# A change to a kernel

A Trainium2 kernel in Tile. Each change is traced through the code before it is run; then its result is given, and at the end why.

## The inputs

From the reference program:

~~~python
D_MODEL = 1024
BATCH = 1
SEQ = 256
DEPTH = 1
N_MIXERS = 2
EPS = 1e-6
ATT_Q_HEADS = 16
ATT_KV_HEADS = 4
ATT_GROUP = ATT_Q_HEADS // ATT_KV_HEADS
ATT_HEAD_DIM = 64
WINDOW = 128
ATT_BLOCK = 128
REL_BUCKETS = 32
REL_MAX_DIST = 128
RET_HEADS = 4
RET_QK_DIM = D_MODEL // RET_HEADS
RET_V_DIM = 2 * RET_QK_DIM
RET_CHUNK = 128
ROPE_BASE = 10000.0
FFN_HIDDEN = -(-8 * D_MODEL // (3 * 256)) * 256
DEPTH_2 = 2
GRID_W = 64
CTX_LEN = 256
LN_EPS = 1e-5
HEAD_DIM = 64
N_HEADS_A = D_MODEL // (2 * HEAD_DIM)
V_DIM = 2 * HEAD_DIM
QK_W = N_HEADS_A * 2 * HEAD_DIM
V_W = N_HEADS_A * V_DIM
ATTN_OUT = V_W
ATTN_SCALE = HEAD_DIM ** -0.5
Q_BLOCK = 128
ROPE_AXIS_PAIRS = HEAD_DIM // 4
CHUNK = 128
SGU_GROUPS = 4
SGU_W = D_MODEL // 2
SGU_GC = SGU_W // SGU_GROUPS
AB_IN = 2 * QK_W + V_W + 2 * SGU_W
AB_OUT = ATTN_OUT + SGU_W
AB_SPLITS = [QK_W, 2 * QK_W, 2 * QK_W + V_W, 2 * QK_W + V_W + SGU_W]
POOL_WINDOWS = (2, 4, 8, 16)
N_POOL_GROUPS = len(POOL_WINDOWS)
P_HEADS = 8
def setup_inputs(seed=0):
    out = dict(first_inputs(seed))
    for name, value in second_inputs(seed + 1).items():
        if name != "x":
            out[name + "_2"] = value
    return out
def setup_inputs(seed=0):
    import zlib
    import numpy as np
    out = dict(_drawn_inputs(seed))
    spreads = {}
    factors = {'att_sink': 64.0,
     'mix_norm_pre': 3.535,
     'mix_norm_post': 2.702,
     'ffn_norm_post': 3.246,
     'ada_b_2': 2.995,
     'diff_lam_2': 5.476,
     'diff_norm_g_2': 23.652,
     'sgu_ln_g_2': 22.225,
     'sgu_ln_b_2': 45.488,
     'sgu_b_2': 7.431,
     'pool_scale_2': 4.878}
    for name, (base, spread) in spreads.items():
        noise = np.random.default_rng([zlib.crc32(name.encode()), seed]).standard_normal(out[name].shape)
        drawn = base * np.exp(spread * noise) if base else spread * noise
        out[name] = __import__('jax').numpy.asarray(drawn.astype(out[name].dtype))
    for name, factor in factors.items():
        out[name] = (out[name] * factor).astype(out[name].dtype)
    return out
~~~

## The kernel

This version passes the check below. Parts that the changes do not touch are left out, as marked.

~~~python
import math
from contextlib import ExitStack
import numpy as np
import concourse.bass as bass
import concourse.tile as tile
from concourse import mybir
from concourse._compat import with_exitstack
F32 = mybir.dt.float32
F32R = mybir.dt.float32r
F16 = mybir.dt.float16
I32 = mybir.dt.int32
U32 = mybir.dt.uint32
AF = mybir.ActivationFunctionType
OP = mybir.AluOpType
AX = mybir.AxisListType.X
P = 128
D = 1024
KD = 8
NTOK = 256
FFT = 22
EPS = 1e-6
LN_EPS = 1e-5
ALPHA = 4.0 ** 0.25
LAM_INIT = 0.8 - 0.6 * math.exp(-0.3 * 0)
NEG = -3.0e38
GSC = 16384.0
PAIRS = [(a, 16 // (a + 1)) for a in range(16)]
NCAND = sum(n for _, n in PAIRS)
C_MPRE, C_MPOST, C_FPRE, C_FPOST = 0, 8, 16, 24
# ... lines 30 to 36 stand in the diff
class _Weights:
    def __init__(self, plan, load, split):
        self.plan, self.load, self.split = plan, load, split
        self.raw, self.parts = {}, {}
        self.loaded = self.done = self.used = 0
    def load_to(self, n):
        while self.loaded < min(n, len(self.plan)):
            self.raw[self.loaded] = self.load(self.plan[self.loaded][1])
            self.loaded += 1
    def split_to(self, n):
        while self.done < min(n, len(self.plan)):
            self.load_to(self.done + 1)
            r = self.raw.pop(self.done)
            self.parts[self.done] = self.split(r, self.plan[self.done][2])
            self.done += 1
            self.load_to(self.done + LOOK)
    def ahead(self, n):
        self.split_to(self.used + n)
    def use(self, key, look=LOOK):
        assert self.plan[self.used][0] == key, (self.plan[self.used][0], key)
        self.split_to(self.used + 1 + look)
        w = self.parts.pop(self.used)
# ... lines 59 to 66 stand in the diff
    for g in AB_ORDER:
        p += [(("ab", g, k), t["ab_in"][g, k], "pool" if g == AB_ORDER[-1] else None) for k in range(4)]
    p += [(("abo", k), t["ab_out"][k], BIG[AB_OUT_ORDER.index(k) % 2] if k in AB_OUT_ORDER[-TAIL:] else None) for k in AB_OUT_ORDER]
    for li in range(2):
        if li == 1:
            p += [(("pi", k), t["pool_in"][k], "pool" if k == 0 else None) for k in range(8)]
            p += [(("pg", k), t["pool_grp"][k], "big") for k in range(2)]
            p += [(("po", k), t["pool_out"][k], BIG[k % 2] if k >= 8 - TAIL else None) for k in range(8)]
        p += [(("wn", li, k), t["wn"][li, k], "pool" if k == 0 else None) for k in range(8)]
        p += [(("wq", li, g), t["wq"][li, g - 8], "pool" if g in Q_POOL else None) for g in range(8, 16)]
# ... lines 77 to 84 left out
O_TAIL = 2
BIG = ("big", "big")
AB_PUMPS = (1,) * 7 + (0,)
KEEP = 2
ADA_AT = 36
AB_ORDER = (2, 0, 6, 7, 3, 4, 5, 1)
# ... lines 91 to 95 left out
def tile_two_blocks(ctx: ExitStack, tc: tile.TileContext, t: dict, taps=None):
# ... lines 97 to 99 left out
    const = ctx.enter_context(tc.tile_pool(name="const", bufs=1))
# ... lines 101 to 103 left out
    p_lo = ctx.enter_context(tc.tile_pool(name="lo", bufs=3))
    p_h = ctx.enter_context(tc.tile_pool(name="hT", bufs=1))
    p_big = ctx.enter_context(tc.tile_pool(name="big", bufs=7))
    p_s1 = ctx.enter_context(tc.tile_pool(name="s1", bufs=5))
# ... lines 108 to 110 left out
    ps_mm = ctx.enter_context(tc.tile_pool(name="mm", bufs=8, space=bass.MemoryType.PSUM))
    p_dr = ctx.enter_context(tc.tile_pool(name="dr", bufs=1, space=bass.MemoryType.DRAM))
    ctx.enter_context(tc.manual_schedule())
    adma = nc.scalar.dma_start
    vec, act, pool, pe, dma = nc.vector, nc.scalar, nc.gpsimd, nc.tensor, nc.sync.dma_start
    def tap(name, src, view=None):
        if name in taps:
            dma(out=taps[name] if view is None else view(taps[name]), in_=src)
    def tap_acc(name, acc):
        if name in taps:
            for i in range(4):
                y = s1(512)
                vec.tensor_copy(out=y, in_=acc[i])
                tap(name, y, lambda a, i=i: a[i // 2 * P:i // 2 * P + P, i % 2 * 512:i % 2 * 512 + 512])
    def mm(shape):
        n = int(np.prod(shape[1:]))
        v = ps_mm.tile([P, 512], F32, tag="mm", name="mm")[:, 0:n]
        return v.rearrange("p (a b) -> p a b", b=shape[2]) if len(shape) == 3 else v
# ... lines 129 to 131 left out
    def s1(n=256, dt=F32):
        return p_s1.tile([P, 512], dt, tag="s1", name="s1")[:, 0:n]
# ... lines 134 to 137 left out
    def big(dt=F32):
        return p_big.tile([P, 4096], dt, tag="big", name="big")
    def big_T(dt, n=16):
        b = big(dt).rearrange("p (k n) -> p k n", n=NTOK)
# ... lines 142 to 147 left out
    def load(src):
        r = p_raw.tile([P, 1024], F32, tag="raw", name="raw")
        dma(out=r, in_=src)
        return r
    def hilo(src, hi, lo, eng=None):
        act.activation(out=hi, in_=src, func=AF.Copy)
        (eng or vec).tensor_tensor(out=lo, in0=src, in1=hi.bitcast(F32), op=OP.subtract)
    spare = []
    def split(r, eng):
        if eng and "big" in eng:
            if not spare:
                b = big(F32R).rearrange("p (z c) -> p z c", z=4)
                spare.extend([(b[:, 0], b[:, 1]), (b[:, 2], b[:, 3])])
            hi, lo = spare.pop(0)
        else:
            hi = p_hi.tile([P, 1024], F32R, tag="hi", name="hi")
            lo = p_lo.tile([P, 1024], F32R, tag="lo", name="lo")
        hilo(r, hi, lo, pool if eng and "pool" in eng else vec)
        return hi, lo
    W = _Weights(_plan(t), load, split)
    def mm3(out, parts):
        n = len(parts)
        for i, (sh, sl, mh, ml) in enumerate(parts):
# ... lines 171 to 173 left out
    def gemm_t(out, w, hT):
        wh, wl = [x.rearrange("p (k c) -> p k c", c=P) for x in w]
        mm3(out, [(wh[:, k, :], wl[:, k, :], hT[0][:, k, :], hT[1][:, k, :]) for k in range(KD)])
    def gemm_n(acc, sT, w, first, last, halves=(0, 1)):
        (sh, sl), (wh, wl) = sT, w
        cs = [slice(c * 512, c * 512 + 512) for c in range(2)]
        for hf in halves:
            o = acc[hf * 2:hf * 2 + 2]
            tk = slice(hf * P, hf * P + P)
            for c in range(2):
                pe.matmul(o[c], lhsT=sh[:, tk], rhs=wh[:, cs[c]], start=first, stop=False)
# ... lines 185 to 192 left out
    def gemm_rows(acc, sTs, keys, first=True, pumps=0, tail=2):
        n = len(sTs)
        for k in range(n - tail):
            gemm_n(acc, sTs[k], W.use(keys[k], ramp(n - k, tail)), first and k == 0, False)
            pump(pumps)
        return [(sTs[k], W.use(keys[k], ramp(n - k, tail))) for k in range(n - tail, n)]
    def gemm_tail(acc, tail, hf):
        tk = slice(hf * P, hf * P + P)
        for c in range(2):
            cs = slice(c * 512, c * 512 + 512)
            for i, ((sh, sl), (wh, wl)) in enumerate(tail):
# ... lines 204 to 209 left out
    def fill(budget):
        credit[0] = min(credit[0] + budget, 4.0) if fill_q else 0.0
        while fill_q and credit[0] > 0:
            c, f = fill_q.pop(0)
            f()
            credit[0] -= c
    def fill_all():
        while fill_q:
            fill_q.pop(0)[1]()
    pending = []
    def pump(n):
        while n > 0 and pending:
            try:
                next(pending[0])
                n -= 1
            except StopIteration:
                pending.pop(0)
    def drain():
        pump(10 ** 6)
    mods = [const.tile([P, 48], F32, name=f"mod{i}") for i in range(4)]
    def ada(w, row, mod, bcol, chunks, group=8, loaded=None, also=None):
        chunks = list(chunks)
        nxt = None if loaded else load(w[chunks[0]])
        for i, j in enumerate(chunks):
            if loaded:
                r = loaded[i]
            else:
                r = nxt
                if i + 1 < len(chunks):
                    nxt = load(w[chunks[i + 1]])
            todo = [(r, row, mod)]
            if also:
                todo.insert(0, (also[2], *also[:2]))
            for o, c, m in todo:
                vec.scalar_tensor_tensor(out=o, in0=r, scalar=1.0, in1=c, op0=OP.mult, op1=OP.mult,
                                         accum_out=m[:, j:j + 1])
                if m is not mod:
                    yield
            if j % group == group - 1:
                s = slice(j - group + 1, j + 1)
# ... lines 250 to 255 stand in the diff
    def row_of(col8):
        b = mm([P, P])[0:8, :]
        pe.transpose(b, col8, ident)
        o = s1(P)[0:8, :]
        act.activation(out=o, in_=b, func=AF.Copy)
        d = p_dr.tile([8, P], F32, tag="row", name="row")
        dma(out=d, in_=o)
        return row_dma(d[:, :].rearrange("a b -> (a b)").unsqueeze(0))
    def row_pe(col8):
        out = t4()
        for q in range(2):
            b = mm([P, 4, P])
            for i in range(4):
                pe.matmul(b[:, i, :], lhsT=col8[:, q * 4 + i:q * 4 + i + 1].to_broadcast([P, P]), rhs=ident,
                          start=True, stop=True)
            act.activation(out=out[:, q * 512:q * 512 + 512], in_=b.rearrange("p a b -> p (a b)"), func=AF.Copy)
        return out
    def row_dma(src):
        r = t4()
        dma(out=r, in_=src.partition_broadcast(P))
# ... lines 276 to 278 left out
        vec.tensor_tensor(out=o, in0=a, in1=b, op=OP.mult)
        return o
    def fold(sc, sh, g=None, b=None):
        s = c8()
        if g is None:
            vec.tensor_scalar(out=s, in0=sc, scalar1=1.0, scalar2=None, op0=OP.add)
            return s, sh
        vec.scalar_tensor_tensor(out=s, in0=sc, scalar=1.0, in1=g, op0=OP.add, op1=OP.mult)
# ... lines 287 to 289 left out
        vec.scalar_tensor_tensor(out=o, in0=sc, scalar=1.0, in1=b, op0=OP.add, op1=OP.mult)
        vec.tensor_tensor(out=o, in0=o, in1=sh, op=OP.add)
        return s, o
    def ln_fold(li, mod):
        o = li * 16
        return fold(mod[:, 32:40], mod[:, 24:32], cols[:, C_LNG + o:C_LNG + o + 8], cols[:, C_LNB + o:C_LNB + o + 8])
    def T_banks(qs=range(4)):
        return {q: mm([P, 2, NTOK]) for q in qs}
    def T_half(bs, src, hf):
        for q, b in bs.items():
            for i in range(2):
                dc = q * 2 + i
                pe.transpose(b[:, i, hf * P:hf * P + P], src[:, hf, dc * P:dc * P + P], ident)
    def T_out(bs, sc, sh, dst, tapname=None, on_vec=(1, 3)):
        for q, b in bs.items():
            f = s1(512).rearrange("p (a b) -> p a b", b=NTOK)
            for i in range(2):
                dc = q * 2 + i
                a, o = sc[:, dc:dc + 1], sh[:, dc:dc + 1]
                if q in on_vec:
                    vec.tensor_scalar(out=f[:, i, :], in0=b[:, i, :], scalar1=a, scalar2=o, op0=OP.mult, op1=OP.add)
# ... lines 311 to 315 left out
    def T_part(bs, fs, q, hf, sc, sh, dst, e1, e2, e3):
        f, tk = fs[q].rearrange("p (a b) -> p a b", b=NTOK), slice(hf * P, hf * P + P)
        for i in range(2):
            a, o = sc[:, q * 2 + i:q * 2 + i + 1], sh[:, q * 2 + i:q * 2 + i + 1]
            if e1 is act:
                act.activation(out=f[:, i, tk], in_=bs[q][:, i, tk], func=AF.Identity, scale=a, bias=o)
            elif e1:
                e1.tensor_scalar(out=f[:, i, tk], in0=bs[q][:, i, tk], scalar1=a, scalar2=o, op0=OP.mult, op1=OP.add)
        hi, lo = [d[:, 2 * q:2 * q + 2, tk] for d in dst]
        if e2:
            e2.activation(out=hi, in_=f[:, :, tk], func=AF.Copy)
        if e3:
            e3.tensor_tensor(out=lo, in0=f[:, :, tk], in1=hi.bitcast(F32), op=OP.subtract)
    def rsqrt(out, var, eps, mul=1.0):
        n = out.shape[-1]
        v = sm(n)
        vec.tensor_scalar(out=v, in0=var, scalar1=mul, scalar2=eps, op0=OP.mult, op1=OP.add)
        pool.tensor_tensor(out=out, in0=v, in1=mhalf[:, 0:n], op=OP.pow)
    def rms_scale(chunks):
        ss = sm(2)
        for i in range(2):
            act.activation(out=s1(512), in_=chunks[i], func=AF.Square, scale=D ** -0.5, accum_out=ss[:, i:i + 1])
        v = sm(1)
        vec.scalar_tensor_tensor(out=v, in0=ss[:, 0:1], scalar=EPS, in1=ss[:, 1:2], op0=OP.add, op1=OP.add)
# ... lines 340 to 342 left out
    def rms_mul(src, dst, hf, r):
        c, d = [chunks_of(z)[hf * 2:hf * 2 + 2] for z in (src, dst)]
        act.activation(out=d[0], in_=c[0], func=AF.Copy, scale=r)
        vec.tensor_scalar(out=d[1], in0=c[1], scalar1=r, scalar2=None, op0=OP.mult)
    def rms_half(src, dst, hf):
        rms_mul(src, dst, hf, rms_scale(chunks_of(src)[hf * 2:hf * 2 + 2]))
    def rms_rows(acc, row, hf):
        r = rms_scale(acc[hf * 2:hf * 2 + 2])
        y = [s1(512) for _ in range(2)]
# ... lines 352 to 354 left out
    def rms_residual(yr, X, hf):
        y, r = yr
        for i, x in enumerate(chunks_of(X)[hf * 2:hf * 2 + 2]):
            vec.scalar_tensor_tensor(out=x, in0=y[i], scalar=r, in1=x, op0=OP.mult, op1=OP.add)
# ... lines 359 to 365 left out
        vec.bn_aggr(out=mv, in_=st_[:, 0:k, :])
# ... lines 367 to 369 left out
    def ln_acc(acc, grow, X, i, stats):
        x, c = chunks_of(X)[i], i % 2
        tmp = s1(512)
        vec.tensor_tensor(out=tmp, in0=acc[i], in1=grow[:, c * 512:c * 512 + 512], op=OP.mult)
        vec.scalar_tensor_tensor(out=x, in0=x, scalar=ALPHA, in1=tmp, op0=OP.mult, op1=OP.add)
        vec.bn_stats(out=stats[:, c, :], in_=x)
    def ln_scale(stats):
        mv, r = sm(2), sm(1)
        vec.bn_aggr(out=mv, in_=stats)
# ... lines 379 to 382 left out
        vec.scalar_tensor_tensor(out=nb, in0=mu, scalar=-1.0, in1=r, op0=OP.mult, op1=OP.mult)
        return r, nb
    def ln_norm(X, n, i, rn, eng):
        x, o, (r, nb) = chunks_of(X)[i], chunks_of(n)[i], rn
        if eng is act:
            act.activation(out=o, in_=x, func=AF.Identity, scale=r, bias=nb)
        else:
            eng.tensor_scalar(out=o, in0=x, scalar1=r, scalar2=nb, op0=OP.mult, op1=OP.add)
    def new_stats():
        return p_c8.tile([P, 2, 6], F32, tag="st", name="st")
    def T_last(bs, fs, out):
        for q, e in ((0, (act, None, None)), (1, (vec, None, None)), (0, (None, act, vec)), (1, (None, act, None)),
                     (3, (vec, None, None)), (1, (None, None, vec)), (2, (act, act, vec)), (3, (None, act, vec))):
            T_part(bs, fs, q, 1, *out, *e)
    def T_room():
        b = big()
        return [b[:, 512 * q:512 * q + 512] for q in range(4)]
    def ln_last(acc, tail, grow, X, n, lgrow, lbrow, store):
        st_ = [new_stats() for _ in range(2)]
        xc, nn = chunks_of(X), chunks_of(n)
        def aff(i, eng, part):
            row = (lgrow, lbrow)[part][:, i % 2 * 512:i % 2 * 512 + 512]
            eng.tensor_tensor(out=xc[i], in0=(nn, xc)[part][i], in1=row, op=(OP.mult, OP.add)[part])
            if part:
# ... lines 407 to 424 left out
        for i in (2, 3):
            s = slice(i % 2 * 512, i % 2 * 512 + 512)
            vec.scalar_tensor_tensor(out=xc[i], in0=nn[i], scalar=r, in1=lbrow[:, s], op0=OP.mult, op1=OP.add)
            store(i, xc[i])
    def ln_residual(acc, tail, grow, X, n, out, mid=None):
        st_ = [new_stats() for _ in range(2)]
# ... lines 431 to 437 left out
        bs = T_banks()
# ... lines 439 to 441 left out
        fs = T_room()
        T_part(bs, fs, 0, 0, *out, act, act, pool)
        ln_acc(acc, grow, X, 3, st_[1])
        q1 = ln_scale(st_[1])
        T_part(bs, fs, 1, 0, *out, act, act, pool)
        T_part(bs, fs, 2, 0, *out, vec, None, None)
# ... lines 448 to 450 left out
        T_part(bs, fs, 3, 0, *out, vec, None, None)
        T_part(bs, fs, 2, 0, *out, None, act, pool)
        T_part(bs, fs, 3, 0, *out, None, act, pool)
# ... lines 454 to 456 left out
        T_last(bs, fs, out)
        if mid:
            mid(1)
    def affine(X, n, lgrow, lbrow, engines):
        for i, (xc, nn) in enumerate(zip(chunks_of(X), chunks_of(n))):
# ... lines 462 to 464 left out
            e.tensor_tensor(out=xc, in0=xc, in1=lbrow[:, s], op=OP.add)
    cols = const.tile([P, NCOLS], F32, name="cols")
    kst = const.tile([P, NK], F32, name="kst")
    xn = big().rearrange("p (z s d) -> p z s d", z=2, s=2)
    X, N = xn[:, 0], xn[:, 1]
    xspill = p_dr.tile([NTOK, D], F32, name="xspill")
    gspill = p_dr.tile([P, NTOK // 8, P, 8], F32, name="gspill")
    crow = t4()
    rb = const.tile([32, 16], F32, name="rb")
    sink = const.tile([P, 16], F32, name="sink")
    oh = t4(512)
    msk = t4(512)
# ... lines 477 to 515 stand in the diff
    kT = B2[:, 2048:2560].rearrange("p (j n) -> p j n", n=NTOK)
    vR = B2[:, 2560:3072].rearrange("p (s c) -> p s c", c=NTOK)
    kv = B2[:, 3072:4096].rearrange("p (s c) -> p s c", c=512)
# ... lines 519 to 539 stand in the diff
            k = k2 * 2 + kk
            w = slice(kk * 512, kk * 512 + 512)
            for hf in range(2):
                tk = slice(hf * P, hf * P + P)
# ... lines 544 to 561 stand in the diff
        if i:
            W.load_to(W.used + 2)
        dma(out=biases[i], in_=bass.AP(tensor=bt.tensor, offset=bt.offset + 8 * i * 512,
                                       ap=[[1, P], [512, 8], [1, 384]]))
    def q_tile(j):
        b = mm([P, NTOK])
        gemm_t(b, W.use(("q", j), 1), hT)
        act.activation(out=qT[:, j, :], in_=b, func=AF.Copy, scale=0.125)
    for hf in range(2):
        act.activation(out=kv[:, hf, :], in_=acc[hf], func=AF.Copy)
    q_tile(0)
    b = mm([P, 2, NTOK])
    for j in range(2):
        for hf in range(2):
            pe.matmul(b[:, j, (1 - hf) * P:(2 - hf) * P], lhsT=kv[:, hf, j * P:j * P + P], rhs=rev, start=True, stop=True)
    act.activation(out=kT, in_=b, func=AF.Copy)
    b = mm([P, 2, NTOK])
# ... lines 579 to 585 stand in the diff
    st = {}
    def a_scores(u):
        j, par = divmod(u, 2)
        kt, g = j // 4, j % 4
        head = (2 * kt + par) * 4 + g
        pr = slice(64 * par, 64 * par + 64)
        sk = sink[:, head:head + 1]
        b = mm([P, 2, NTOK])
        for hf in range(2):
            pe.matmul(b[:, hf, :], lhsT=qT[pr, j, hf * P:hf * P + P], rhs=kT[pr, kt, :], start=True, stop=True)
        lg = s1(512).rearrange("p (s q) -> p s q", q=NTOK)
        for hf in range(2):
            vec.tensor_tensor(out=lg[:, hf, :], in0=b[:, hf, :],
                              in1=biases[head // 8][:, head % 8, P * hf:P * hf + NTOK], op=OP.add)
        m = sm(2)
        vec.tensor_reduce(out=m, in_=lg, axis=AX, op=OP.max)
        nm = sm(2)
        vec.tensor_scalar(out=nm, in0=m, scalar1=sk, scalar2=-1.0, op0=OP.max, op1=OP.mult)
        st["l", u] = lg, nm, sk
    def a_exp(u):
        lg, nm, sk = st.pop(("l", u))
        dn = sm(4)
        for hf in range(2):
# ... lines 609 to 612 left out
    def a_norm(u):
        lg, dn = st.pop(("e", u))
        rc = sm(2)
        vec.tensor_tensor(out=rc, in0=dn[:, 0:2], in1=dn[:, 2:4], op=OP.add)
        vec.reciprocal(out=rc, in_=rc)
        vec.tensor_scalar(out=lg[:, 0, :], in0=lg[:, 0, :], scalar1=rc[:, 0:1], scalar2=None, op0=OP.mult)
        act.activation(out=lg[:, 1, :], in_=lg[:, 1, :], func=AF.Copy, scale=rc[:, 1:2])
        st["p", u] = lg
    def a_transpose(u):
        lg = st.pop(("p", u))
        b = mm([P, 2, NTOK])
        for s in range(2):
            for hf in range(2):
                pe.transpose(b[:, s, hf * P:hf * P + P], lg[:, hf, s * P:s * P + P], ident)
        pT = pT_buf[u % 8]
        act.activation(out=pT, in_=b, func=AF.Copy)
        st["t", u] = pT
    def a_values(u):
        j, par = divmod(u, 2)
        pT = st.pop(("t", u))
        if par == 0:
            st["o", j] = mm([P, NTOK])
        o = st["o", j]
        kvh = 2 * (j // 4) + par
        for s in range(2):
            pe.matmul(o[64 * par:64 * par + 64, :], lhsT=vR[:, s, kvh * 64:kvh * 64 + 64], rhs=pT[:, s, :],
                      start=(s == 0), stop=(s == 1))
    def a_out(j):
        hilo(st.pop(("o", j)), oTh[:, j, :], oTl[:, j, :])
    acc_o = []
    def o_tile(k):
        if k == 0:
# ... lines 645 to 654 stand in the diff
            a_norm(u - 2)
        if u < 16:
            a_scores(u)
        if u >= 6 and u % 2 == 0 and (u - 6) // 2 < 8:
            a_out((u - 6) // 2)
        W.ahead(2 if u % 2 else 0)
        if 0 <= u - 3 < 16:
            a_transpose(u - 3)
        if 0 <= u - 4 < 16:
            a_values(u - 4)
        if u < 16:
            a_exp(u)
        if u % 2 == 0 and u // 2 + 1 < 8:
# ... lines 668 to 674 stand in the diff
    gemm_tail(acc, tail, 0)
    y0 = rms_rows(acc, prow, 0)
    drain()
    s2c, b2c = fold(mod1[:, 32:40], mod1[:, 24:32], cols[:, C_FPRE:C_FPRE + 8])
    rms_residual(y0, X, 0)
    gemm_tail(acc, tail, 1)
    y1 = rms_rows(acc, prow, 1)
    rx = rms_scale(chunks_of(X)[0:2])
    rms_residual(y1, X, 1)
    bs = T_banks()
    hT = hT_tiles()
# ... lines 686 to 688 left out
    out, fs = (s2c, b2c, hT), T_room()
    T_part(bs, fs, 0, 0, *out, act, act, pool)
    T_part(bs, fs, 2, 0, *out, vec, None, None)
    rms_mul(X, N, 1, rx)
    T_part(bs, fs, 1, 0, *out, act, act, pool)
    T_part(bs, fs, 3, 0, *out, vec, None, None)
    T_part(bs, fs, 2, 0, *out, None, act, pool)
    T_part(bs, fs, 3, 0, *out, None, act, pool)
    T_half(bs, N, 1)
    T_last(bs, fs, out)
    W.ahead(2)
    cT = big_T(F32R, 8)
    CB = big()
# ... lines 702 to 704 left out
    dma(out=ccrow, in_=t["c_ctx"].partition_broadcast(P))
    dma(out=crow2, in_=t["c_2"].partition_broadcast(P))
    for hf in range(2):
        dma(out=N[:, hf, :], in_=t["ctx"][hf * P:hf * P + P, :])
    mod2, mod3, modc = mods[1], mods[2], mods[3]
    pending.append(ada(t["ada2"][0], crow2, mod2, C_AB2, range(0, 16), also=(ccrow, modc, CB[:, 0:1024])))
    pending.append(ada(t["ada1"], crow, mod1, C_AB1, range(40, 48)))
    pending.append(ada(t["ada2"][0], crow2, mod2, C_AB2, range(16, 40)))
# ... lines 713 to 715 left out
    def ff_post(j, b):
        a = s1()
        act.activation(out=a, in_=b[:, 0, :], func=AF.Silu)
        u = s1()
        vec.tensor_tensor(out=u, in0=a, in1=b[:, 1, :], op=OP.mult)
        hilo(u, uT[j][0], uT[j][1])
    prev = None
    for j in range(FFT):
        b = mm([P, 2, NTOK])
        gemm_t(b[:, 0, :], W.use(("fi", j, 0)), hT)
        if j == 0:
            silu_row(ccrow)
            silu_row(crow2)
        if prev is not None:
            ff_post(*prev)
        pump(2 if j < 16 else 1)
        gemm_t(b[:, 1, :], W.use(("fi", j, 1)), hT)
# ... lines 733 to 741 left out
    acc = [mm([P, 512]) for _ in range(4)]
    for k in range(FFT - 4):
        if k == FFT - 6:
            prow = row_of(cmul(mod1[:, 40:48], cols[:, C_FPOST:C_FPOST + 8]))
        gemm_n(acc, uT[k], W.use(("fo", k)), k == 0, False)
        pump(k % 2)
    tail = gemm_rows(acc, uT[-4:], [("fo", k) for k in range(FFT - 4, FFT)], False, 0)
    sc, sh = fold(mod2[:, 8:16], mod2[:, 0:8])
    QB = big()
# ... lines 751 to 753 left out
    kT = big().rearrange("p (h n) -> p h n", n=512)
    vA = big().rearrange("p (s c) -> p s c", c=D)
    lam = const.tile([P, 4], F32, name="lam")
    def rope(o, hf):
        x3 = o.rearrange("p (g z f) -> p g z f", z=2, f=32)
        a, bb = x3[:, :, 0, :], x3[:, :, 1, :]
        cs = cosT[:, hf, 0:32].unsqueeze(1).to_broadcast([P, 8, 32])
        sn = sinT[:, hf, 0:32].unsqueeze(1).to_broadcast([P, 8, 32])
        r = t4(512)
        r3 = r.rearrange("p (g z f) -> p g z f", z=2, f=32)
        tb = s1(512).rearrange("p (z g f) -> p z g f", z=2, f=32)
        vec.tensor_tensor(out=tb[:, 0], in0=bb, in1=sn, op=OP.mult)
        vec.tensor_tensor(out=tb[:, 1], in0=a, in1=sn, op=OP.mult)
        vec.tensor_tensor(out=r3[:, :, 0, :], in0=a, in1=cs, op=OP.mult)
        vec.tensor_tensor(out=r3[:, :, 1, :], in0=bb, in1=cs, op=OP.mult)
        pool.tensor_tensor(out=r3[:, :, 0, :], in0=r3[:, :, 0, :], in1=tb[:, 0], op=OP.subtract)
        pool.tensor_tensor(out=r3[:, :, 1, :], in0=r3[:, :, 1, :], in1=tb[:, 1], op=OP.add)
        return r
    def nat_T(r, dst):
        b = mm([P, 4, P])
        for i in range(4):
            pe.transpose(b[:, i, :], r[:, i * P:i * P + P], ident)
        act.activation(out=dst, in_=b, func=AF.Copy)
    todo = []
    def do_next():
        if todo:
            todo.pop(0)()
    def ab_evac(gidx, o4):
        q4 = gidx % 2 * 4
        q5 = gidx % 2 * 512
        if gidx < 4:
# ... lines 785 to 788 left out
            def ctx_copy(hf):
                rs[2 + hf] = t4(512)
                act.activation(out=rs[2 + hf], in_=o4[2 + hf], func=AF.Copy)
            steps = [lambda: rot(0), lambda: rot(1), lambda: nat_T(rs[0], dst[:, q4:q4 + 4, off:off + P]),
                     lambda: nat_T(rs[1], dst[:, q4:q4 + 4, off + P:off + 2 * P])]
            todo.extend(steps[i] for i in ((0, 2, 1, 3) if gidx == 1 else range(4)))
            if gidx >= 2:
                todo.append(lambda: [ctx_copy(hf) for hf in range(2)])
                todo.append(lambda: [nat_T(rs[2 + hf], dst[:, q4:q4 + 4, hf * P:hf * P + P]) for hf in range(2)])
        elif gidx < 6:
            todo.insert(0, lambda: [act.activation(out=vA[:, (i + 2) % 4, q5:q5 + 512], in_=o4[i], func=AF.Copy)
                                 for i in range(4)])
        else:
            todo.append(lambda: [act.activation(out=(gu if gidx == 6 else gv)[:, hf, :], in_=o4[hf],
                                                func=AF.Gelu_apprx_tanh) for hf in range(2)])
    def ab_group(gidx, pumps=0, lead=0):
# ... lines 805 to 807 left out
        o4 = {i: mm([P, 512]) for i in ((2, 3) if kvg else ())}
        csrc = [(cT, i - 2, o4[i]) for i in o4]
        def tile_mm(k2, w, srcs):
            wh, wl = w
            for (s, hf, o) in srcs:
                tk = slice(hf * P, hf * P + P)
                for kk in range(2):
                    k = k2 * 2 + kk
# ... lines 816 to 820 left out
        for k2 in range(lead):
            ws.append(W.use(("ab", gidx, k2), 1))
            tile_mm(k2, ws[k2], csrc)
            yield
        o4.update({i: mm([P, 512]) for i in range(2)})
        srcs = [(hT, i, o4[i]) for i in range(2)]
        for k2 in range(4):
            if k2 < lead:
                tile_mm(k2, ws[k2], srcs)
            else:
                tile_mm(k2, W.use(("ab", gidx, k2)), csrc + srcs)
            for _ in range(len(o4) // 2):
                do_next()
            pump(int((k2 + 1) * pumps) - int(k2 * pumps))
            if k2 == 3:
                ab_evac(gidx, o4)
            yield
    def lam_prep():
        lamv = t4(256)
        dma(out=lamv, in_=t["diff_lam"].partition_broadcast(P))
        for i in range(2):
            vec.scalar_tensor_tensor(out=s1(64), in0=lamv[:, i * 128:i * 128 + 64], scalar=1.0,
# ... lines 843 to 845 left out
        vec.tensor_tensor(out=lam[:, 2:3], in0=lam[:, 0:1], in1=lam[:, 1:2], op=OP.subtract)
        vec.tensor_scalar(out=lam[:, 3:4], in0=lam[:, 2:3], scalar1=LAM_INIT, scalar2=-1.0, op0=OP.add, op1=OP.mult)
    iota2 = const.tile([P, P, 2], F16, name="iota2")
    cand16 = const.tile([P, 2, 8, 16], F16, name="cand16")
    rank16 = const.tile([P, 16, 16], F16, name="rank16")
    dng = const.tile([P, 1], F32, name="dng")
    vec.tensor_scalar(out=dng, in0=cols[:, C_DNG:C_DNG + 1], scalar1=1.0 - LAM_INIT, scalar2=None, op0=OP.mult)
# ... lines 853 to 857 left out
    def gate_steps():
        sws = s1(512).rearrange("p (g c) -> p g c", c=P)
        dma(out=sws, in_=t["sgu_w"])
        ln = ccrow
        dma(out=ln, in_=t["sgu_ln"].partition_broadcast(P))
        yield
        for hf in range(2):
# ... lines 865 to 867 left out
            vec.tensor_tensor(out=gv[:, hf, :], in0=gv[:, hf, :], in1=ln[:, 512:1024], op=OP.add)
            yield
        for hf in range(2):
            b = mm([P, 4, P])
            for g in range(4):
                pe.matmul(b[:, g, :], lhsT=sws[:, g, :], rhs=gv[:, hf, g * P:g * P + P], start=True, stop=True)
            for g in range(4):
                vec.scalar_tensor_tensor(out=gu[:, hf, g * P:g * P + P], in0=b[:, g, :],
                                         scalar=cols[:, C_SGUB + g:C_SGUB + g + 1],
                                         in1=gu[:, hf, g * P:g * P + P], op0=OP.add, op1=OP.mult)
            yield
        for g2 in range(2):
            b = mm([P, 2, NTOK])
            for i in range(2):
                g = g2 * 2 + i
                for hf in range(2):
                    pe.transpose(b[:, i, hf * P:hf * P + P], gu[:, hf, g * P:g * P + P], ident)
            s = slice(4 + g2 * 2, 6 + g2 * 2)
            hilo(b, c1[:, s, :], c1[:, 8 + s.start:8 + s.stop, :])
            yield
    hT = hT_tiles()
    groups = [ab_group(gidx, pumps, 2 * (gidx == AB_ORDER[0])) for gidx, pumps in zip(AB_ORDER, AB_PUMPS)]
# ... lines 890 to 893 left out
    next(groups[0])
    bs = T_banks()
# ... lines 896 to 899 left out
    next(groups[0])
    T_out(bs, sc, sh, hT, "ab_hx")
    for gidx, g in zip(AB_ORDER[:-1], groups):
        for _ in g:
            pass
        if gidx == 7:
            gate = gate_steps()
            todo.extend([lambda: next(gate, None)] * 7)
        if gidx == 4:
            lam_prep()
            iota_f = t4(512)
            dma(out=iota_f, in_=t["iota"])
    vec.tensor_copy(out=cand16.rearrange("p z j k -> p (z j) k"), in_=cand_c[:, 0:16].unsqueeze(2).to_broadcast([P, 16, 16]))
    vec.tensor_copy(out=rank16, in_=cand_c[:, 16:32].unsqueeze(2).to_broadcast([P, 16, 16]))
    vec.tensor_copy(out=iota2, in_=iota_f.rearrange("p (i n) -> p i n", n=4)[:, :, 0:2])
# ... lines 915 to 918 left out
        h, hf = divmod(u, 2)
# ... lines 920 to 930 left out
        vec.tensor_scalar(out=mx, in0=mx, scalar1=-0.125, scalar2=None, op0=OP.mult)
# ... lines 932 to 942 left out
        vec.reciprocal(out=rc, in_=dn)
        vec.tensor_tensor(out=rc[:, 1:2], in0=rc[:, 1:2], in1=lam[:, 3:4], op=OP.mult)
# ... lines 945 to 948 left out
        vec.scalar_tensor_tensor(out=e[0], in0=e[0], scalar=rc[:, 0:1], in1=e[1], op0=OP.mult, op1=OP.add)
# ... lines 950 to 959 left out
        h, hf = divmod(u, 2)
# ... lines 961 to 993 left out
    def at(u, first, step=2, n=8):
# ... lines 995 to 1031 left out
        for _ in range((2, 2, 1, 1, 1, 1)[u - 16] if u >= 16 else 0):
# ... lines 1033 to 1040 left out
    def peer(li, hT, zacc, mod, before_a, ada_next, after):
# ... lines 1042 to 1233 left out
        def a_tile(e):
# ... lines 1235 to 1240 left out
            if e % 2 == 1:
                g, o, b = e // 16, (e % 16) - 1, held.pop("a")
                if g not in A:
                    A[g] = big()
                a_post.append(lambda: act.activation(out=grp(g)[:, o:o + 2, :], in_=b, func=AF.Gelu_apprx_tanh))
        def a_flush():
            while a_post:
                a_post.pop(0)()
        def w_pair(e2, room=None):
            w = grp(e2 // 8)[:, (e2 % 8) * 2:(e2 % 8) * 2 + 2, :]
            if room is None:
                wh, wl = [s1(512, F32R).rearrange("p (a n) -> p a n", n=NTOK) for _ in range(2)]
# ... lines 1253 to 1256 left out
        def v_tile(e, nxt=True):
            if ("w", e // 2) not in held:
                w_pair(e // 2)
            w = W.use(("v", li, e), ramp(P - e, TAIL))
            wh, wl = held["w", e // 2]
            sT = (wh[:, e % 2, :], wl[:, e % 2, :])
            if e % 2 == 1:
                held.pop(("w", e // 2))
            if nxt and e % 2 == 0 and e + 2 < P:
                held_next.append(e // 2 + 1)
            if e < P - TAIL:
                gemm_n(acc, sT, w, e == 0, False)
                if e % 2 == 0 and held_next:
                    w_pair(held_next.pop())
# ... lines 1271 to 1273 left out
            else:
                tail.append((sT, w))
        held_next, tail = [], []
        for k in range(2, 8):
            gemm_n(zacc, (hT[0][:, k, :], hT[1][:, k, :]), W.use(("wn", li, k)), False, k == 7)
        for i, (c, e) in enumerate(zip(chunks_of(nat), (act, vec, act, vec))):
            if e is act:
                act.activation(out=c, in_=zacc[i], func=AF.Copy)
# ... lines 1282 to 1299 left out
        for e in range(1, 112):
# ... lines 1301 to 1305 left out
            if ada_next is not None and e >= ADA_AT:
                if e == ADA_AT:
                    pending.append(ada_next())
                pump(e % 4 == 1 if fill_q else 1)
        a_flush()
        acc = [mm([P, 512]) for _ in range(4)]
# ... lines 1312 to 1314 left out
        for e in range(112, 128):
            a_tile(e)
            pump(e % 2)
# ... lines 1318 to 1320 left out
        for e in range(16, 64):
            g_next(e)
            v_tile(e)
            pump(e % 3 == 0)
        for e in range(64, 128):
            if e == 96:
                xn = big().rearrange("p (z s d) -> p z s d", z=2, s=2)
                dma(out=xn[:, 0], in_=xspill.rearrange("(s p) d -> p s d", p=P))
# ... lines 1329 to 1334 left out
            if e < 112:
                pump(e % 3 == 0)
        return acc, xn, grow, tail, out
    def early_rows(key, hT):
        zacc, held = [], []
        def rows(hf):
            if hf == 0:
                held.extend(W.use(key(k), 1 - k) for k in range(2))
                zacc.extend(mm([P, 512]) for _ in range(4))
            for k in range(2):
                gemm_n(zacc, (hT()[0][:, k, :], hT()[1][:, k, :]), held[k], k == 0, False, (hf,))
        return zacc, rows
    def layer_tail(li, acc, tail, grow, scsh, mod, xn, after, ada_next=None):
        X, n = xn[:, 0], xn[:, 1]
        rows = [row_dma(t[z][2 * li:2 * li + 1, :]) for z in ("ln_g", "ln_b")]
        hT = hT_tiles()
        zacc, q_in = early_rows(lambda k: ("wn", li, k), lambda: hT)
        ln_residual(acc, tail, grow, X, n, (*scsh, hT), q_in)
        W.ahead(2)
        def before_a():
            affine(X, n, *rows, [pool] * 4)
            dma(out=xspill.rearrange("(s p) d -> p s d", p=P), in_=X)
        acc, xn, grow, tail, out = peer(li, hT, zacc, mod, before_a, ada_next, after)
# ... lines 1358 to 1363 left out
    def crow_next():
        row = row_dma(t["c_2"])
        silu_row(row)
        yield from ada(t["ada2"][0], row, mod2, C_AB2, range(40, 48))
        yield from ada(t["ada2"][1], row, mod3, C_AB2 + 48, range(0, 48))
    hT = {}
    zacc, pool_in = early_rows(lambda k: ("pi", k), lambda: hT)
    def to_pool():
        o, o2 = C_LNG + 8, C_LNB + 8
        sc, sh = fold(mod3[:, 8:16], mod3[:, 0:8], cols[:, o:o + 8], cols[:, o2:o2 + 8])
        hT.update(enumerate(hT_tiles()))
        return (sc, sh, hT.values()), pool_in
    xn, rows = layer_tail(0, acc, tail, grow, scsh, mod2, xn, to_pool, crow_next)
    X, N = xn[:, 0], xn[:, 1]
    W.ahead(2)
    PB = big()
    band = PB[:, 0:2048].rearrange("p (s g n) -> p s g n", g=4, n=NTOK)
    dma(out=band, in_=t["band"])
# ... lines 1382 to 1386 left out
    tail = gemm_rows(acc, [(hT[0][:, k, :], hT[1][:, k, :]) for k in range(2, 8)], [("pi", k) for k in range(2, 8)],
# ... lines 1388 to 1391 left out
    act.activation(out=zc[0], in_=acc[0], func=AF.Copy)
    vec.tensor_copy(out=zc[1], in_=acc[1])
    mb = [mm([P, 2, NTOK]) for _ in range(4)]
    act.activation(out=zc[2], in_=acc[2], func=AF.Copy)
    vec.tensor_copy(out=zc[3], in_=acc[3])
    W.ahead(5)
# ... lines 1398 to 1407 left out
    def pg_scale(g, b):
        f = s1(512).rearrange("p (a n) -> p a n", n=NTOK)
        for et in range(2):
            sc = cols[:, C_PSC + g * 2 + et:C_PSC + g * 2 + et + 1]
            if g % 2:
                vec.tensor_scalar(out=f[:, et, :], in0=b[:, et, :], scalar1=sc, scalar2=None, op0=OP.mult)
            else:
                act.activation(out=f[:, et, :], in_=b[:, et, :], func=AF.Copy, scale=sc)
        return g, f
    for q in range(2):
        wh, wl = [x.rearrange("p (g k e) -> p g k e", k=2, e=NTOK) for x in W.use(("pg", q), 1 - q)]
        for gg in range(2):
            g = q * 2 + gg
            b = mm([P, 2, NTOK])
# ... lines 1422 to 1425 left out
            gb.append((g, b))
# ... lines 1427 to 1429 left out
    acc = [mm([P, 512]) for _ in range(4)]
    tail = gemm_rows(acc, [(gTh[:, k, :], gTl[:, k, :]) for k in range(8)], [("po", k) for k in range(8)], tail=TAIL)
    def store(i, x):
        dma(out=t["out"][i // 2 * P:i // 2 * P + P, i % 2 * 512:i % 2 * 512 + 512], in_=x)
# ... lines 1434 to 1440 left out
def _shape_constants():
# ... lines 1442 to 1448 left out
    ang = np.concatenate([row[:, None] * inv, col[:, None] * inv], axis=-1).astype(f)
# ... lines 1450 to 1452 left out
    first = np.cumsum([0] + [n for _, n in PAIRS[:8]])
    kst[:, K_CAND:K_CAND + 8] = first[1:]
    kst[:, K_CAND + 8:K_CAND + 16] = np.diff(first)
# ... lines 1456 to 1462 left out
    for g, w in enumerate((2, 4, 8, 16)):
        for i in range(NTOK):
            lo, hi = max(i - w // 2, 0), min(i + w - w // 2, NTOK)
            band[g, lo:hi, i] = f(1.0) / f(hi - lo)
            band[g, i, i] -= 1.0
    band = band.reshape(4, 2, P, NTOK).transpose(2, 1, 0, 3)
    iota = np.tile(np.repeat(np.arange(P), 4).astype(f), (P, 1))
    return {"iota": iota, "kst": kst, "relhot": relhot, "band": band}
def _layout(i):
    def tT(w, n):
        return w.reshape(KD, P, n, P).transpose(2, 1, 0, 3).reshape(n, P, 1024)
    def colv(v):
        return v.reshape(-1, P).T
    out = dict(_shape_constants())
    out["x"] = i["x"][0]
    out["c"], out["c_2"], out["c_ctx"] = i["c"], i["c_2"], i["c_ctx_2"][None]
# ... lines 1479 to 1488 stand in the diff
    out["att_q"] = tT(wqkv[:, :1024].reshape(D, 16, 64)[:, order].reshape(D, 1024), 8)
    out["att_kv"] = wqkv[:, 1024:].reshape(4, 2, P, 512).transpose(0, 2, 1, 3).reshape(4, P, 1024)
    out["att_o"] = i["att_w_o"][0].reshape(16, 64, D)[order].reshape(8, P, D)
    out["ffn_in"] = tT(i["ffn_w_in"][0], 2 * FFT)
    out["ffn_out"] = i["ffn_w_out"][0].reshape(FFT, P, D)
    out["ab_in"] = i["ab_w_in_2"][0].reshape(4, 2, P, 8, 512).transpose(3, 0, 2, 1, 4).reshape(8, 4, P, 1024)
    out["ab_out"] = i["ab_w_out_2"][0].reshape(12, P, D)
    out["diff_lam"] = i["diff_lam_2"].reshape(1, 256)
    out["sgu_ln"] = np.concatenate([i["sgu_ln_g_2"], i["sgu_ln_b_2"]], axis=1)
    out["sgu_w"] = i["sgu_w_2"][0].transpose(2, 0, 1)
    out["ln_g"] = i["ln_g_2"].reshape(4, D)
    out["ln_b"] = i["ln_b_2"].reshape(4, D)
    out["pool_in"] = i["pool_w_in_2"][0].reshape(8, P, D)
    out["pool_grp"] = i["pool_w_grp_2"][0].reshape(2, 2, 2, P, 256).transpose(0, 3, 1, 2, 4).reshape(2, P, 1024)
    out["pool_out"] = i["pool_w_out_2"][0].reshape(8, P, D)
    out["wn"] = i["peer_wq_2"][:, :, :1024].reshape(2, 8, P, 1024)
    out["wq"] = np.stack([tT(w[:, 1024:], 8) for w in i["peer_wq_2"]])
    out["keys"] = i["peer_keys_2"].reshape(2, 16, P, P).transpose(0, 3, 1, 2).reshape(2, P, 2048)
    out["u"] = i["peer_u_2"].reshape(2, P, P, KD, P).transpose(0, 1, 4, 3, 2).reshape(2, P, P, 1024)
    out["v"] = i["peer_v_2"].reshape(2, P, P, D)
    return {k: np.ascontiguousarray(v) for k, v in out.items()}
def kernel(**inputs):
# ... lines 1511 to 1521 left out
    return r.results[0]["out_0_dram"].reshape(1, NTOK, D)
~~~

## The check

Each version is built for the chip and then run in the instruction-level simulator with its race detector on. The run must end, and the outputs must be finite and agree with the reference within bounds. A version can fail by a data race, a semaphore race, a deadlock, NaN or inf, wrong values, a read of memory that it has not written, or a refusal by the build. The simulator fills memory that was never written with NaN and refuses most reads of bytes that still belong to an earlier tile. Tile gives a tile its slot at its first write; tiles of one tag take their slots in the order in which the code first writes them, while other ready work may be reordered; a deadlock over slots is found when the kernel is built.

## Change 1, to the kernel above

~~~diff
--- before.py
+++ after.py
@@ -30,7 +30,8 @@
 C_AB1, C_AB2 = 32, 80
 C_LNG, C_LNB = 176, 208
 C_DNG, C_SGUB, C_PSC = 240, 241, 245
-NCOLS = 253
+C_CC = 253
+NCOLS = C_CC + 8
 K_ID, K_REV, K_COS, K_SIN, K_CAND = 0, 128, 256, 384, 512
 NK = 512 + 64
 LOOK = 2
@@ -59,8 +60,8 @@
         self.used += 1
         return w
 def _plan(t):
-    p = [(("q", j), t["att_q"][j], "pool") for j in range(8)]
-    p += [(("o", k), t["att_o"][k], ("big", "big pool")[k % 2] if k >= 8 - O_TAIL else "pool" if k % 2 else None) for k in range(8)]
+    p = [(("q", j), t["att_q"][j], None) for j in range(8)]
+    p += [(("o", k), t["att_o"][k], "big" if k >= 8 - O_TAIL else None) for k in range(8)]
     for j in range(FFT):
         p += [(("fi", j, z), t["ffn_in"][z * FFT + j], "pool" if j + z == 0 or z == 1 else None) for z in range(2)]
     p += [(("fo", k), t["ffn_out"][k], None) for k in range(FFT)]
@@ -250,6 +251,42 @@
                 for o, c, m in todo:
                     vec.tensor_tensor(out=m[:, s], in0=m[:, s], in1=cols[:, bcol + s.start:bcol + s.stop], op=OP.add)
             yield
+    def ada_pe(groups, pieces=None):
+        todo = [(g, q) for g in groups for q in range(4)]
+        nxt = None if pieces else load(t["ada1n"][todo[0]])
+        done = []
+        def finish(g, b):
+            f = s1(256)
+            act.activation(out=f, in_=b[:, 0:256], func=AF.Copy)
+            def columns():
+                o = b[:, 256:260].rearrange("p (h a) -> p h a", a=2)
+                for a in range(2):
+                    pe.matmul(o[:, :, a], lhsT=f[:, a * P:a * P + P], rhs=strips, start=True, stop=True)
+                vec.tensor_tensor(out=mods[0][:, g * 4:g * 4 + 4], in0=b[:, 256:260],
+                                  in1=cols[:, C_AB1 + g * 4:C_AB1 + g * 4 + 4], op=OP.add)
+            done.append(columns)
+        for i, (g, q) in enumerate(todo):
+            if pieces:
+                r = pieces[i]
+            else:
+                r = nxt
+                nxt = load(t["ada1n"][todo[i + 1]]) if i + 1 < len(todo) else None
+            r = r.rearrange("p (z h n) -> p z h n", z=2, h=2)
+            if q == 0:
+                b = mm([P, 512])
+            for z in range(2):
+                c = cols[:, C_CC + 2 * q + z:C_CC + 2 * q + z + 1].to_broadcast([P, 32])
+                for h in range(2):
+                    o = 64 * z + 32 * h
+                    pe.matmul(b[o:o + 32, 0:256], lhsT=c, rhs=r[:, z, h, :], start=q == 0, stop=q == 3)
+            while done:
+                done.pop()()
+            if q == 3:
+                finish(g, b)
+            yield
+        yield
+        while done:
+            done.pop()()
     def silu_row(row):
         act.activation(out=row, in_=row, func=AF.Silu)
         return row
@@ -477,39 +514,44 @@
     btab = p_dr.tile([16, 512], F32, name="btab")
     for s in range(2):
         dma(out=X[:, s, :], in_=t["x"][s * P:s * P + P, :])
+    dma(out=cols[:, 0:C_AB2], in_=t["cols"][:, 0:C_AB2])
+    dma(out=cols[:, C_CC:NCOLS], in_=t["cols"][:, C_CC:NCOLS])
     dma(out=kst[:, 0:256], in_=t["kst"][:, 0:256])
-    dma(out=crow, in_=t["c"].partition_broadcast(P))
     dma(out=rb, in_=t["rel_bias"])
     dma(out=oh[0:32, :], in_=t["relhot"][0:32, :])
     dma(out=msk[0:16, :], in_=t["relhot"][32:48, :])
-    dma(out=cols[:, 0:C_AB2], in_=t["cols"][:, 0:C_AB2])
-    order, early, kvw = [], [], big()
-    for q in range(4):
+    early, kvw = [], big()
+    for i, g in enumerate((2, 0, 3, 1)):
         a = big().rearrange("p (c k) -> p c k", c=4)
-        for i, j in enumerate((8 + 2 * q, 2 * q)):
-            dma(out=a[:, 2 * i:2 * i + 2, :], in_=t["ada1"][j:j + 2].rearrange("c p k -> p c k"))
-            order += [j, j + 1]
-        early += [a[:, i, :] for i in range(4)]
-        dma(out=kvw[:, q * 1024:q * 1024 + 1024], in_=t["att_kv"][q])
+        for q in range(4):
+            dma(out=a[:, q, :], in_=t["ada1n"][g, q])
+            early.append(a[:, q, :])
+        if i % 2:
+            for q in range(i - 1, i + 1):
+                dma(out=kvw[:, q * 1024:q * 1024 + 1024], in_=t["att_kv"][q])
     W.load_to(W.used + 2)
     dma(out=sink, in_=t["sink"].partition_broadcast(P))
+    dma(out=crow, in_=t["c"].partition_broadcast(P))
     mhalf = const.tile([P, 2], F32, name="mhalf")
     vec.memset(mhalf, -0.5)
     mod1 = mods[0]
-    first = ada(t["ada1"], crow, mod1, C_AB1, order, 2, early)
+    act.activation(out=cols[:, C_CC:NCOLS], in_=cols[:, C_CC:NCOLS], func=AF.Silu)
     ident = kst[:, K_ID:K_ID + P]
     rev = kst[:, K_REV:K_REV + P]
     cosT = kst[:, K_COS:K_COS + P].rearrange("p (s f) -> p s f", s=2)
     sinT = kst[:, K_SIN:K_SIN + P].rearrange("p (s f) -> p s f", s=2)
     cand_c = kst[:, K_CAND:K_CAND + 32]
+    strips = const.tile([P, 2], F32, name="strips")
+    vec.tensor_tensor(out=strips, in0=ident[:, 0:64:32], in1=ident[:, 64:128:32], op=OP.add)
+    first = ada_pe((2, 0, 3, 1), early)
     bs = T_banks()
+    b = mm([P, 512])
+    pe.matmul(b[0:16, :], lhsT=rb, rhs=oh[0:32, :], start=True, stop=True)
+    vec.tensor_tensor(out=msk[0:16, :], in0=b[0:16, :], in1=msk[0:16, :], op=OP.add)
+    adma(out=btab, in_=msk[0:16, :])
     for hf in range(2):
         rms_half(X, N, hf)
         T_half(bs, N, hf)
-        if hf == 0:
-            silu_row(crow)
-    b = mm([P, 512])
-    pe.matmul(b[0:16, :], lhsT=rb, rhs=oh[0:32, :], start=True, stop=True)
     hT = hT_tiles()
     B2 = big()
     qT = B2[:, 0:2048].rearrange("p (j n) -> p j n", n=NTOK)
@@ -519,21 +561,10 @@
     acc = [mm([P, 512]) for _ in range(2)]
     s1c = const.tile([P, 8], F32, name="s1c")
     kvs, fs = {}, {}
-    def kv_prep(k2):
-        j = k2 * 2
-        kvs[k2] = split(kvw[:, k2 * 1024:k2 * 1024 + 1024], "pool")
-        for i in range(4):
-            if i == 2 and k2:
-                kv_T(k2 - 1, None, vec)
-                kv_mm(k2 - 1)
-            next(first)
-        vec.scalar_tensor_tensor(out=s1c[:, j:j + 2], in0=mod1[:, 8 + j:10 + j], scalar=1.0,
-                                 in1=cols[:, C_MPRE + j:C_MPRE + j + 2], op0=OP.add, op1=OP.mult)
-    def kv_T(k2, eng, lo):
-        if eng:
-            fs[k2] = s1(512)
+    def kv_T(k2):
+        fs[k2] = s1(512)
         for hf in range(2):
-            T_part(bs, fs, k2, hf, s1c, mod1[:, 0:8], hT, eng, eng, lo)
+            T_part(bs, fs, k2, hf, s1c, mod1[:, 0:8], hT, vec if hf else act, act, vec)
     def kv_mm(k2):
         wh, wl = kvs[k2]
         for kk in range(2):
@@ -544,18 +575,26 @@
                 pe.matmul(acc[hf], lhsT=hT[0][:, k, tk], rhs=wh[:, w], start=(k == 0), stop=False)
                 pe.matmul(acc[hf], lhsT=hT[0][:, k, tk], rhs=wl[:, w], start=False, stop=False)
                 pe.matmul(acc[hf], lhsT=hT[1][:, k, tk], rhs=wh[:, w], start=False, stop=(k == 7))
-    for k2 in range(4):
-        kv_prep(k2)
-        if k2 == 1:
-            vec.tensor_tensor(out=msk[0:16, :], in0=b[0:16, :], in1=msk[0:16, :], op=OP.add)
-            adma(out=btab, in_=msk[0:16, :])
-        kv_T(k2, act, None)
-    W.ahead(0)
-    kv_T(3, None, vec)
+    for i in range(4):
+        next(first)
+    for part in range(2):
+        for i in range(5):
+            next(first, None)
+        j = part * 4
+        vec.scalar_tensor_tensor(out=s1c[:, j:j + 4], in0=mod1[:, 8 + j:12 + j], scalar=1.0,
+                                 in1=cols[:, C_MPRE + j:C_MPRE + j + 4], op0=OP.add, op1=OP.mult)
+        for k2 in range(part * 2, part * 2 + 2):
+            kvs[k2] = split(kvw[:, k2 * 1024:k2 * 1024 + 1024], None)
+            kv_T(k2)
+        if part == 0:
+            for i in range(3):
+                next(first)
+        for k2 in range(part * 2, part * 2 + 2):
+            kv_mm(k2)
+    silu_row(crow)
     W.ahead(2)
-    kv_mm(3)
     dma(out=kst[:, 256:], in_=t["kst"][:, 256:])
-    dma(out=cols[:, C_AB2:], in_=t["cols"][:, C_AB2:])
+    dma(out=cols[:, C_AB2:C_CC], in_=t["cols"][:, C_AB2:C_CC])
     biases = [big()[:, 0:8 * 384].rearrange("p (h k) -> p h k", k=384) for _ in range(2)]
     bt = btab[:, :]
     for i in range(2):
@@ -579,7 +618,7 @@
     for hf in range(2):
         pe.matmul(b[:, 1 - hf, :], lhsT=rev, rhs=kv[:, hf, 256:512], start=True, stop=True)
     act.activation(out=vR, in_=b, func=AF.Copy)
-    pending.append(ada(t["ada1"], crow, mod1, C_AB1, range(16, 36)))
+    pending.append(ada_pe(range(4, 10)))
     oTh, oTl = big_T(F32R, 8)
     pT_all = big()
     pT_buf = [pT_all[:, 512 * i:512 * i + 512].rearrange("p (s q) -> p s q", q=NTOK) for i in range(8)]
@@ -645,10 +684,6 @@
             acc_o.extend(mm([P, 512]) for _ in range(4))
         gemm_n(acc_o, (oTh[:, k, :], oTl[:, k, :]), W.use(("o", k), 2), k == 0, False)
     for u in range(16 + 6):
-        if u == 10:
-            late = big().rearrange("p (c k) -> p c k", c=4)
-            dma(out=late[:, 0:4, :], in_=t["ada1"][36:40].rearrange("c p k -> p c k"))
-            pending.append(ada(t["ada1"], crow, mod1, C_AB1, range(36, 40), loaded=[late[:, i, :] for i in range(4)]))
         if u == 12:
             prow_c = cmul(mod1[:, 16:24], cols[:, C_MPOST:C_MPOST + 8])
         if 0 <= u - 2 < 16:
@@ -668,7 +703,7 @@
             q_tile(u // 2 + 1)
         if 16 <= u < 22:
             o_tile(u - 16)
-        pump((u > 1) + (u > 16))
+        pump(1 + u % 2)
     acc = acc_o
     prow = row_pe(prow_c)
     tail = gemm_rows(acc, [(oTh[:, k, :], oTl[:, k, :]) for k in range(6, 8)], [("o", k) for k in range(6, 8)], False, tail=O_TAIL)
@@ -1479,10 +1514,11 @@
     out["ctx"] = i["ctx_2"][0]
     out["cols"] = np.concatenate(
         [colv(i[k]) for k in ("mix_norm_pre", "mix_norm_post", "ffn_norm_pre", "ffn_norm_post", "ada_b", "ada_b_2",
-                              "ln_g_2", "ln_b_2", "diff_norm_g_2", "sgu_b_2", "pool_scale_2")], axis=1)
+                              "ln_g_2", "ln_b_2", "diff_norm_g_2", "sgu_b_2", "pool_scale_2", "c")], axis=1)
     out["rel_bias"] = i["rel_bias"]
     out["sink"] = i["att_sink"]
     out["ada1"] = i["ada_w"][0].T.reshape(48, P, D)
+    out["ada1n"] = i["ada_w"][0][:, :5120].reshape(4, 2, P, 10, 512).transpose(3, 0, 2, 1, 4).reshape(10, 4, P, 1024)
     out["ada2"] = i["ada_w_2"].transpose(0, 2, 1).reshape(2, 48, P, D)
     order = [(2 * kt + par) * 4 + g for kt in range(2) for g in range(4) for par in range(2)]
     wqkv = i["att_w_qkv"][0]
~~~

### Trace

1. The hunks in order.
- Constants: `C_CC = 253`, `NCOLS` 261; `cols` gains 8 columns.
- `_plan`: q and o weights lose "pool"; their `lo` is made on vec.
- New `ada_pe`: tag "mm" bank `b`, tag "s1" tile `f`, tag "raw" loads, `strips`, writes `mods[0]`.
- Load block: `cols` DMAs moved, `ada1n` into four "big" tiles, Silu on `cols[:, 253:261]`, `strips`; bias matmul into `b` moved before `T_half`.
- `kv_prep` removed; `kv_T` simplified.
- New kv loop driving `first`; `silu_row(crow)` moved; `cols[:, C_AB2:C_CC]`.
- `pending.append(ada_pe(range(4, 10)))`.
- `late` block removed.
- `pump(1 + u % 2)`.
- Layout: `c` appended to `cols`; `ada1n`.

2. Does the layout match the arithmetic? `ada_w[0][:, :5120]` reshapes to (q4, z2, P, g10, 512), so row k = (2q+z)·128+p, and `ada1n[g, q]` is [P, (z, 512)]. In the kernel `r` is (z, h, n=256), so column = g·512 + h·256 + n. `c` is column `C_CC + 2q + z`, which is `colv(c)` chunk 2q+z. Rows and chunks agree.

3. Does the accumulation stay sound? Strip `o = 64z + 32h` gives partitions 0, 32, 64, 96, one quadrant each, columns 0:256 of `b`. Each has `start=q == 0`. The Trainium skill, "PSUM — Partial Sum Buffer", states that a start clears bits for the bank only in the quadrants written, and that groups in different quadrants are independent. K is 128, so these are column tiles, not row tiles. After q=3, strip (z,h) holds the z-half sum, repeated over 32 rows.

4. Does `columns` give the right mod columns? `strips[:, 0]` is one at partitions 0 and 64, `strips[:, 1]` at 32 and 96 (`ident[:, 0:64:32]` plus `ident[:, 64:128:32]`). So `o[m, h, a]` = f[32h, a·128+m] + f[64+32h, a·128+m], the sum over z. Its position 256 + 2h + a is chunk 4g + 2h + a, matching `mods[0][:, g*4:g*4+4]` and the bias at `C_AB1 + g*4`. The second `start=True` clears bits only; the a=0 data stays readable. All 128 partitions of `f` were written by the four strips.

5. Are mod columns ready in the kv phase? Generator `first`, groups (2,0,3,1), 16 items. Four nexts: items 0–3, `finish(2)`. Part 0, five nexts: item 4 runs `columns(2)`, item 7 `finish(0)`, item 8 starts g3 and runs `columns(0)`. `s1c[:, 0:4]` reads `mod1[:, 8:12]` (g2); `kv_T(0)`, `kv_T(1)` read `mod1[:, 0:4]` (g0). Three nexts: items 9–11. Part 1: item 12 runs `columns(3)`, item 15 `finish(1)`; the fifth next passes the loop's yield and stops at the trailing bare `yield`, before `while done`.

6. So `columns(1)` needs a recount. Nexts: 4 + 5 + 3 = 12 run items 0–11. Part 1 nexts 13–16 run items 12–15, each stopping at the in-loop `yield`. Next 17 resumes after item 15's yield, leaves the loop and stops at the second `yield`. The final `while done: done.pop()()` would need next 18, and no printed line calls `first` again; it is never put in `pending`. `columns(1)`, the only writer of `mods[0][:, 4:8]`, is never traced.

7. Who reads those bytes? Part 1 has `s1c[:, 4:8]` from `mod1[:, 12:16]` (g3, written at item 12), fine. Then `kv_T(2)` calls `T_part(bs, fs, 2, hf, s1c, mod1[:, 0:8], ...)` with `o = sh[:, q*2+i]`, columns 4 and 5, as `bias=o` on act for hf 0. `kv_T(3)` reads columns 6 and 7. Other printed writers of `mod1`: `ada_pe(range(4, 10))` covers 16:40, `ada(... range(40, 48))` covers 40:48; the old `ada` with `order` that wrote 0:16 is removed. Columns 4:8 of `mod0` are never written, and the first act `T_part` of `kv_T(2)` reads them: a read of unwritten SBUF, which the simulator either refuses or returns as NaN. The NaN enters `hT` chunks 4–7, then `acc`, `kv`, `qT` and the output.

8. Can a slot deadlock come first, at the build? PSUM "mm" has 8 slots, given at first write. Order: bias `b` (released after the vec add into `msk`), `bs` 4 banks at `T_half`. g2 bank: 5 live. Item 4 opens g0 (6), then `columns(2)` frees g2. Item 8 opens g3, frees g0. `kv_T(0)`, `kv_T(1)` free `bs[0]`, `bs[1]`. `kv_mm(0)` takes `acc` 2: `bs[2]`, `bs[3]`, g3, `acc` = 5. g1 opens at 6. The g1 bank's last accessor is the `finish` copy, so it is released. No excess here.

9. In the attention loop the generator holds one bank, two for a moment at q=0. The second bank waits only on its own first write, while `columns` of the older group follows it on PE. Others live: scores bank (freed by vec adds traced earlier), transpose bank, `st["o", j]` up to two, q tile. Pumps: u even 1, odd 2, total 3 per pair; 24 items are reached at u=15, trailing yield at u=16, final `columns(9)` at u=17. At u=16 `acc_o` takes 4, with g9's bank and `o` tiles 5, 6, 7 in turn, plus transposes: at u=17 4 + 1 + 2 + 1 = 8. This fits, tightly.

10. `prow_c` at u=12 reads `mod1[:, 16:24]`, groups 4 and 5. After u=5 nine items are done; item 8 ran `columns(5)`. Written well before u=12. `fold(mod1[:, 32:40], mod1[:, 24:32], ...)` follows `drain()`.

11. Tag "s1", 5 slots: `f` lives from `finish` to the next item. Attention holds `lg` from scores u to transpose u−3, four live at the peak, plus `f` makes five. `finish(4)` falls at u=2 (item 3), `columns` at the u=3 pump; at u=3 `lg0..lg3` plus `f` = 5. `finish` on odd u has its `columns` on the next u, again 3 held plus `f` plus the new `lg`. At u=16, `lg13..15` plus `f` = 4. It fits.

12. Tag "big", 7 slots: `xn`, four `a`, `kvw` = 6, `B2` the seventh, same as before; `hT_tiles` is among the left-out lines. `crow` Silu precedes its remaining reader, `ada(... range(40, 48))`. `cols[:, C_CC:NCOLS]` is loaded before its Silu, and the later DMA stops at `C_CC`.

13. Operand legality: a broadcast `lhsT` of one column is used already in `row_pe` at [P, P]; here [P, 32] to partition 96. The Trainium skill, "TensorE: Matmul & The Clock Gate", allows column tiles at 0/32/64/96 but also notes a hardware bug for quadrant 3; a refusal there is possible, not shown by printed lines. The strided `o[:, :, a]` output stays in one bank.

14. Weighing. The missing last step of `first` is certain on every schedule: `mods[0][:, 4:8]` has no writer and `kv_T(2)` reads it. The tile `mod0` is partly written, so the bytes are either fresh memory filled with NaN or refused as unwritten; `const` has its own slot with no earlier tile. A build refusal over partition 96 is possible but lower. The forecast is failure at that read; with NaN fill for never-written memory, either report is open, and the unwritten read itself is met first.

Verdict before the run: it reads memory that it has not written, or goes out of bounds (chance of passing: 4 in 100).

### Result

The version read memory that it had not written, or went out of bounds.

~~~text
RuntimeError: Attempt to read data for sbuf tensor mod0_95 (id: 6) accessed memory that's uninitialized
~~~

## Trying a fix

Step 6 found it: `mod0_95` is `mods[0]`, whose columns 4:8 await an eighteenth `next`, while the code makes seventeen. Step 7 names the readers. A repair must run `columns(1)` before `kv_T(2)`; one more call in part 1 does so, leaving the attention loop's pump count alone.

~~~diff
--- before.py
+++ after.py
@@ -579,5 +579,5 @@
         next(first)
     for part in range(2):
-        for i in range(5):
+        for i in range(5 + part):
             next(first, None)
         j = part * 4
~~~

Part 1 now makes six calls; the last runs `columns(1)`, and the default `None` absorbs the generator's end. All of `mods[0][:, 0:16]` is then written before its readers. The g1 bank and its `f` live slightly longer, but both are finished before `kv_T(2)`, with about five PSUM banks live. The remaining risk is a fault in values or attention-stage slots that the early stop hid; the build already got through the slots once. Chance of passing: 88 in 100.

The patched version passed the check.

The run confirms that six calls in part 1 let the check pass, with values in bounds and no slot fault; nothing was run on a chip. The patch cures the fault and gives up no part of the change: the program now holds the missing add into `mods[0]`, ahead of `kv_T(2)` in the code. Dropping the bare `yield` in `ada_pe` is another place to mend, and no run tested it.

## Why change 1 failed

The deciding rule comes from the code: a generator that emits instructions emits only those up to the `yield` where its last `next` stops. Work placed after the final `yield` needs one call more than there are yields. Before the change, `ada` over `order` wrote columns 0:16 with no deferred step.

A chip would be harmed too: the failing program holds no writer for those bytes, so `hT` chunks 4 to 7 would be shifted by stale SBUF contents (not run).

The trace in hindsight. Steps 6 and 7 decided it; their count of 17 calls against 18 holds.

Step 9: "4 + 1 + 2 + 1 = 8" is 7 in code order, since `a_out(5)` at u=16 precedes the opening of `o` tile 6; its "up to two" `o` tiles is likewise one in code order. Step 11: "`finish` on odd u has its `columns` on the next u" holds only for u=7; at u=5 and u=13 both fall in the same u, and after u=15 `columns` comes at u=17.

Step 12 rested on left-out `hT_tiles`, and its "`B2` the seventh" counts `tile()` calls: in the printed code the DMAs into `biases` come before `B2`'s first write, the copy into `kv`. The failing run reached the simulator and the patched version passed, so the slot doubts are closed, and step 13's refusal at partition 96 is closed for the build that the check makes; nothing was run on a chip. Step 14's doubt is settled: the read was refused, not passed on as NaN.

To carry over. When a generator that emits instructions defers a write past its last `yield` and is driven by counted `next` calls, count the calls against the yields plus one. Confirm that each column read afterwards has an emitted writer.
